# A change to a kernel

A Trainium2 kernel in raw Bass. Each change is traced through the code before it is run; then its result is given, and at the end why.

## The inputs

From the reference program:

~~~python
D_MODEL = 1024
BATCH = 1
SEQ = 512
DEPTH = 1
N_MEM = 256
ROPE_THETA = 500000.0
Q_BLOCK = 128
NEG_INF = -1e30
LN_EPS = 1e-5
RMS_EPS = 1e-6
DIFF_HEADS = 4
DIFF_QK_DIM = 64
DIFF_V_DIM = 128
DIFF_ROT_DIM = DIFF_QK_DIM // 4
MLA_HEADS = 4
MLA_Q_RANK = 256
MLA_KV_RANK = 128
MLA_NOPE_DIM = 128
MLA_ROPE_DIM = 64
MLA_V_DIM = 128
MIX_WIDTH = DIFF_HEADS * DIFF_V_DIM + MLA_HEADS * MLA_V_DIM
DIFF_Q_COLS = DIFF_HEADS * 2 * DIFF_QK_DIM
DIFF_K_COLS = DIFF_HEADS * 2 * DIFF_QK_DIM
DIFF_V_COLS = DIFF_HEADS * DIFF_V_DIM
IN_COLS = DIFF_Q_COLS + DIFF_K_COLS + DIFF_V_COLS + MLA_Q_RANK + MLA_KV_RANK + MLA_ROPE_DIM
IN_SPLITS = (DIFF_Q_COLS,
             DIFF_Q_COLS + DIFF_K_COLS,
             DIFF_Q_COLS + DIFF_K_COLS + DIFF_V_COLS,
             DIFF_Q_COLS + DIFF_K_COLS + DIFF_V_COLS + MLA_Q_RANK,
             DIFF_Q_COLS + DIFF_K_COLS + DIFF_V_COLS + MLA_Q_RANK + MLA_KV_RANK)
MEM_HEADS = 4
MEM_HEAD_DIM = 128
N_EXPERTS = 64
TOP_K = 8
~~~

The reference program's inputs, by name, type and shape:

~~~text
x: float32 [1, 512, 1024]
mem: float32 [1, 256, 1024]
positions: int32 [1, 512]
w_in: float32 [1, 1024, 1984]
lam_q1: float32 [1, 64]
lam_k1: float32 [1, 64]
lam_q2: float32 [1, 64]
lam_k2: float32 [1, 64]
diff_subln_g: float32 [1, 128]
mla_q_norm_g: float32 [1, 256]
mla_w_uq: float32 [1, 256, 768]
mla_kv_norm_g: float32 [1, 128]
mla_w_ukv: float32 [1, 128, 1024]
mla_out_norm_g: float32 [1, 128]
w_o: float32 [1, 1024, 1024]
ln1_g: float32 [1, 1024]
ln1_b: float32 [1, 1024]
mem_w_q: float32 [1, 1024, 512]
mem_w_k: float32 [1, 1024, 512]
mem_w_v: float32 [1, 1024, 512]
mem_w_o: float32 [1, 512, 1024]
ln2_g: float32 [1, 1024]
ln2_b: float32 [1, 1024]
router_w: float32 [1, 1024, 64]
router_bias: float32 [1, 64]
exp_w_gate: float32 [1, 64, 1024, 256]
exp_w_up: float32 [1, 64, 1024, 256]
exp_w_down: float32 [1, 64, 256, 1024]
sh_w_gate: float32 [1, 1024, 256]
sh_w_up: float32 [1, 1024, 256]
sh_w_down: float32 [1, 256, 1024]
ln3_g: float32 [1, 1024]
ln3_b: float32 [1, 1024]
~~~

## The kernel

This version passes the check below. Parts that the changes do not touch are left out, as marked.

~~~python
import math
from contextlib import ExitStack
import concourse.bass as bass
import numpy as np
from concourse import mybir
F32 = mybir.dt.float32
BF16 = mybir.dt.bfloat16
I32 = mybir.dt.int32
U32 = mybir.dt.uint32
ALU = mybir.AluOpType
ACT = mybir.ActivationFunctionType
AX = mybir.AxisListType
P = 128
SEQ = 512
D = 1024
NT = SEQ // P
NC = D // P
N_MEM = 256
IN_COLS = 1984
LAT = 1536
THETA = 500000.0
ROT_D = 16
ROT_M = 64
HD = 4
QK_D = 64
NOPE = 128
ROPE = 64
N_EXP = 64
F_EXP = 256
N_GRP = 8
TOPK_GRP = 4
TOP_K = 8
ROUTED_SCALE = 2.5
ALPHA = 2.0 ** 0.25
LAM_INIT = 0.8 - 0.6 * math.exp(-0.3 * 0)
LN_EPS = 1e-5
RMS_EPS = 1e-6
# ... lines 38 to 48 stand in the diff
MAX_EXTRA = 39
SLOTS_N = 4
LAST_TURNS = 3
EXTRA_TURNS = MAX_EXTRA // 3
OWNERS = (MAX_EXTRA + 3) // 4
FINAL_ROWS_AT = NT + OWNERS + 2
NO_ROW = 2 * SEQ * TOP_K
SLOT = 3 * NC * F_EXP
PE_TERMS = [(0, 5), (0, 4), (0, 1), (1, 5), (1, 4), (1, 1)] + [(2, k) for k in (5, 4, 3, 2, 1)] + [(3, k) for k in (3, 2, 1)]
DVE_TERMS = [(t, k) for t in range(NT) for k in (7, 6)] + [(3, 5), (3, 4)] + [
    (t, k) for t in (0, 1) for k in (3, 2)]
POOL_TILES = (0, 1, 2)
def whole(slot):
    return ((slice(0, P), slot),)
def halves(a, b):
    return (slice(0, 64), a), (slice(64, P), b)
LONG = [whole(0), whole(0), whole(1), halves(2, 3)]
PLAIN = [whole(0), whole(1), halves(2, 3)]
SPLIT = [halves(0, 1), halves(2, 3)]
ROUNDS = 3
FIXED_TURNS = [SPLIT, SPLIT] + ROUNDS * [LONG, PLAIN, PLAIN] + [LONG]
FINAL_TURNS = [SPLIT]
LAST0 = len(FIXED_TURNS)
FIXED_ITEMS = [(k, parts) for k, items in enumerate(FIXED_TURNS) for parts in items]
LAST_ITEMS = [(0, parts) for parts in PLAIN]
FINAL_ITEMS = [(k, parts) for k, items in enumerate(FINAL_TURNS) for parts in items]
N_LAST = len(LAST_ITEMS)
N_FINAL = len(FINAL_ITEMS)
LAST_ITEM0 = len(FIXED_ITEMS)
EXTRA_COL = LAST_ITEM0 + LAST_TURNS * N_LAST
FINAL_COL = EXTRA_COL + MAX_EXTRA
LIST_COLS = FINAL_COL + N_FINAL
EXTRA_ROW = LAST0 - 1 + LAST_TURNS
FINAL_ROW = EXTRA_ROW + EXTRA_TURNS
FETCH_ROWS = FINAL_ROW + len(FINAL_TURNS)
RANKS = [(4, 4, 8, [(20, 4)]), (4, 2, 12, [(20, 4)]), (12, 2, 16, [(20, 3), (6, 2), (2, 2)]),
         (6, 2, 2 * LAST_ITEM0, [(6, 3), (2, 2)]),
         (8, 1, 14, [(20, 4), (1, 2)]), (12, 1, 20, [(20, 3), (6, 2), (1, 2)]),
         (6, 1, 2 * LAST_ITEM0 + 4, [(6, 3), (1, 2)]), (4, 1, 4, [(1, 4)]), (4, 1, 2 * FINAL_COL, [(1, 4)]),
         (4, 1, 0, [(1, 4)])]
SECOND_RANK = 52
class Chain:
    def __init__(self, eng, sem):
        self.eng, self.sem, self.n = eng, sem, 0
    def __call__(self, ins):
# ... lines 94 to 99 left out
def build(nc, x, mem, positions, w_in, lam_q1, lam_k1, lam_q2, lam_k2, diff_subln_g, mla_q_norm_g,
# ... lines 101 to 106 left out
    with ctx:
# ... lines 108 to 161 left out
        banks = [ctx.enter_context(nc.psum_tensor(f"bank{i}", [P, 512], F32)) for i in range(8)]
# ... lines 163 to 204 left out
        PF = PR[:, :, :].rearrange("p t n -> p (t n)")
# ... lines 206 to 209 left out
        XGT = [PF[:, 3072 + i * 1024:4096 + i * 1024].rearrange("p (c n) -> p c n", c=NC) for i in range(3)]
# ... lines 211 to 262 left out
        dve_step, act_step = sem("dve_step"), sem("act_step")
# ... lines 264 to 271 left out
        pt_done, pt_copied, o_done, o_copied = sem("pt_done"), sem("pt_copied"), sem("o_done"), sem("o_copied")
# ... lines 273 to 294 left out
        first_turned, xt_first = sem("first_item_transposed"), sem("first_item_copied")
# ... lines 296 to 318 left out
        AT_GROUP = {g: j for j, g in enumerate(FRONT)}
# ... lines 320 to 328 left out
        UNIT = {unit: u for u, unit in enumerate(UNITS)}
        EVENTS = []
        for u, (at, unit) in enumerate(timed):
# ... lines 332 to 334 left out
        for t in range(NT):
            b = 8 * t
            EVENTS += [(b + 8.6, "norm_heads", t), (b + OUT0 + 1.1, "ln1_half", t), (b + LN1A, "ln1_stats", t),
                       (b + LN1Z, "ln1_z", t), (OUT2_AT[t][0] + 0.1, "ln2_half", t), (OUT2_AT[t][2], "ln2_stats", t)]
            EVENTS += [(b + HTA + 0.2 + 0.3 * i, "ln1_affine", (t, i)) for i in range(4)]
            if t < NT - 1:
                EVENTS += [(OUT2_AT[t][3], "ln2_z", t)]
                EVENTS += [(OUT2_AT[t][3] + 0.2 + 0.3 * i, "ln2_affine", (t, i)) for i in range(4)]
            else:
                EVENTS += [(OUT2_AT[t][2] + 0.05, "ln2_rows", t), (OUT2_AT[t][3], "ln2_bias", t)]
            for at, job, part in ([(b + 9.5, ("mixT", t, g), None) for g in range(2)]
                                  + [(b + OUT0 + i * 2 + k, ("out", t, i), k) for i in range(2) for k in range(2)]
                                  + [(b + HTA, ("hT", t, g), None) for g in range(2)]
                                  + [(b + QCA + 0.5 * k, ("qc", t), k) for k in range(2)]
                                  + [(b + M2T, ("mix2T", t), None)]
                                  + [(OUT2_AT[t][i], ("out2", t, i), None) for i in range(2)]
                                  + [(H2T_AT[t], ("h2T", t, g), None) for g in range(2)]):
                EVENTS.append((at, "aux", (job, part)))
        EVENTS += [(LOGITS_AT[k], "aux", (("logits", k), None)) for k in range(2)]
        mem_parts = [(job, part) for job in (("kmem", 1), ("vmem", 0), ("vmem", 1)) for part in range(PARTS[job[0]])]
        EVENTS += [(MEM_AT[i], "aux", arg) for i, arg in enumerate(mem_parts)]
        EVENTS.sort(key=lambda e: e[0])
        for what in ("scores", "transpose", "values"):
            assert UNITS == [e[2] for e in EVENTS if e[1] == what]
        def last_part(job, part):
            return part is None or part == PARTS[job[0]] - 1
        JOBS = [e[2][0] for e in EVENTS if e[1] == "aux" and last_part(*e[2])]
        JOB = {job: j for j, job in enumerate(JOBS)}
        assert [e[2][0] for e in EVENTS if e[1] == "aux" and e[2][1] in (None, 0)] == JOBS
        def job_on_dve(job):
            return job[0] in ("out", "out2") or (job[0] in ("hT", "h2T") and job[2] == 1)
        def job_copied(eng, job):
            j, same = JOB[job], job_on_dve(job)
            n = sum(job_on_dve(i) == same for i in JOBS[:j + 1])
            eng.wait_ge(aux_dve if same else aux_act, n)
        POW, col = {}, 0
        asks = [("lat", t) for t in range(NT)]
        for _, what, arg in EVENTS:
            if what == "values" and arg[0] == "m" and arg[2] == HD - 1:
                asks.append(("mix", arg[1]))
            elif what in ("ln1_stats", "ln2_stats"):
                asks.append((what[:3], arg))
        asks += [("ln3", t) for t in range(NT)]
        for name in asks:
            width = {"lat": 2, "mix": 8}.get(name[0], 1)
            POW[name] = (len(POW), col, width)
            col += width
        SHIFTS = [name for name in POW if name[0] == "ln1" or name[0] == "ln2" and name[1] < NT - 1]
        def shift(name):
            at = 2 + 4 * (name[0] == "ln2")
            return SHIFTS.index(name), MV[:, at:at + 1]
        def power(name):
            n, c, w = POW[name]
            return n, POWB[:, c:c + w]
        STEP0, s = [], 0
        for kind, _, _ in UNITS:
            STEP0.append(s)
            s += 2 if kind == "d" else 1
        UNIT_OF_STEP = [u for u, (k, _, _) in enumerate(UNITS) for _ in range(2 if k == "d" else 1)]
        def steps(u):
            return range(STEP0[u], STEP0[u] + (2 if UNITS[u][0] == "d" else 1))
# ... lines 396 to 401 stand in the diff
            four = bank[:, :].rearrange("p (c n) -> p c n", c=4)
            if g[0] == "xT":
                copy(AT[:, 4 * g[2]:4 * g[2] + 4, g[1] * P:(g[1] + 1) * P], four, None)
            elif g[0] == "proj":
                c0, w = BLOCKS[g[1]]
                copy(PR[:, g[2], c0:c0 + w], bank[:, 0:w], None)
            elif g[0] == "cqT":
                copy(CQT[:, g[1], :], bank[:, :], gcol[:, g[1]:g[1] + 1])
            elif g[0] == "ckvT":
                copy(CKVT, bank[:, :], gcol[:, 2:3])
            elif g[0] == "kpT":
                copy(KPT, bank[:, :], None)
            elif g[0] == "qkT":
                copy((QDT if g[1] < 4 else KDT)[:, g[1] % 4, :], bank[:, :], None)
            elif g[0] == "memT":
                copy(MEMT[:, 4 * g[2]:4 * g[2] + 4, g[1] * P:(g[1] + 1) * P], four, None)
            elif g[0] == "kmem":
                copy(KMT[:, 2 * g[1]:2 * g[1] + 2, :], bank[:, :].rearrange("p (h n) -> p h n", h=2), None)
            elif g[0] == "qn":
                copy(QNT[:, g[1], :], bank[:, :], None)
            elif g[0] == "kn":
                copy(KNT[:, g[1], :], bank[:, :], None)
            elif g[0] == "vm":
                copy(VML[:, g[1], :], bank[:, :], None)
            elif g[0] == "qpT":
                copy(QPT[:, g[1], :], bank[:, :], None)
        def y_banks(b):
            return banks[2 + 2 * (b % 2):4 + 2 * (b % 2)]
        def last_start(k):
            return k * N_LAST + LAST_ITEM0
        def lag(b):
            return 1 if b == 0 else 2
        def ring(b):
            return b % 3
        def last_ring(b):
            return (LAST_ITEM0 + b) % 3
        def ring_uses(k, b):
            return b // 3
        def last_uses(k, b):
            return k * (N_LAST // 3) + (LAST_ITEM0 + b) // 3
        block = ctx.enter_context(nc.Block())
        def gate_weights(eng, b, e):
            eng.dma_start(SLOTS[b][0][:, 0, :, :], exp_w_gate[0, e, :, :].rearrange("e (p c) n -> (e p) c n", c=NC)
                          ).then_inc(gate_in[b], 16)
        def up_weights(eng, b, e):
# ... lines 447 to 455 left out
        def _(sp):
# ... lines 457 to 469 left out
            for i, g in enumerate((ln1_g, ln1_b)):
# ... lines 471 to 478 left out
            for i, g in enumerate((ln2_g, ln2_b)):
# ... lines 480 to 487 left out
            for g, w in enumerate((sh_w_gate, sh_w_up)):
# ... lines 489 to 511 left out
            for i, at in enumerate((slice(0, 6), slice(6, NC))):
# ... lines 513 to 520 left out
            def stretch(s, items, turn):
# ... lines 522 to 524 left out
                for b, (turn_no, parts) in enumerate(items):
# ... lines 526 to 601 left out
        def _(pool):
# ... lines 603 to 753 left out
            def turned(i, first=False):
                if first:
                    pool.wait_ge(xt_first, 2)
# ... lines 757 to 792 left out
        def _(act):
            act.wait_ge(const_ready, 1)
            act.activation(spare[:, :], half[:, :], ACT.Copy)
            def small_loads():
                act.wait_ge(win_in[NC - 1], 16)
                with nc.allow_non_contiguous_dma(reason="a few hundred words"):
                    act.dma_start(pos_i[:, :], positions[0, :].rearrange("(t p) -> p t", p=P)).then_inc(small_in, 16)
                    for i, v in enumerate((lam_q1, lam_k1, lam_q2, lam_k2)):
                        act.dma_start(lam_in[:, i, :], v[0:1, :].partition_broadcast(P)).then_inc(small_in, 16)
                    act.dma_start(gcol[:, 0:2], mla_q_norm_g[0, :].rearrange("(c p) -> p c", p=P)).then_inc(small_in, 16)
                    for i, v in enumerate((mla_kv_norm_g, diff_subln_g, mla_out_norm_g)):
                        act.dma_start(gcol[:, 2 + i:3 + i], v[0, :].rearrange("(p c) -> p c", c=1)).then_inc(small_in, 16)
                for i, v in enumerate((ln1_g, ln1_b)):
                    act.dma_start(ln1_col[:, i, :], v[0, :].rearrange("(p c) -> p c", c=NC)).then_inc(ln1_col_in, 16)
                act.dma_start(rbias[:, :], router_bias[0:1, :].partition_broadcast(P)).then_inc(small_in, 16)
            def copy(dst, src, s, scale=1.0):
                act.activation(dst, src, ACT.Copy, scale=scale).then_inc(s, 1)
            def drain_group(j):
                act.wait_ge(grp_done, j + 1)
                front_dest(act, j, lambda dst, src, g: copy(dst, src, grp_act, 1.0 if g is None else g))
# ... lines 813 to 836 left out
            def pt_copy(u):
# ... lines 838 to 840 left out
                copy(PTB[u % 2][:, 0:keys(u)], banks[4][:, 0:keys(u)], pt_copied)
            def copy_job(job):
# ... lines 843 to 845 left out
                if job[0] == "mixT":
                    g = job[2]
                    copy(MIXT[:, 4 * g:4 * g + 4, :], v, aux_act, gcol[:, 5 - g:6 - g])
# ... lines 849 to 854 left out
                elif job[0] == "qc":
                    copy(QCT, v, aux_act)
                elif job[0] == "mix2T":
                    copy(OCT, v, aux_act)
                elif job[0] == "kmem":
                    copy(KMT[:, 2 * job[1]:2 * job[1] + 2, :], banks[6 + j % 2][:, :].rearrange("p (h n) -> p h n", h=2),
                         aux_act)
                elif job[0] == "vmem":
                    copy(VM[:, job[1], :], banks[6 + j % 2][:, :], aux_act)
                elif job[0] == "logits":
                    t0, n = (0, NT - 1) if job[1] == 0 else (NT - 1, 1)
                    act.activation(SC[:, t0:t0 + n, :], banks[6 + j % 2][:, 0:n * N_EXP]
                                   .rearrange("p (t e) -> p t e", t=n), ACT.Sigmoid).then_inc(aux_act, 1)
                else:
                    copy(AT[:, 0:4, job[1] * P:(job[1] + 1) * P], v, aux_act)
            def normalise(name, t, done):
                n, cols = power((name, t))
                i, nm = shift((name, t))
                act.wait_ge(shift_ready, i + 1)
                act.activation(X[:, t, :], X[:, t, :], ACT.Identity, bias=nm, scale=cols).then_inc(done, 1)
            act.wait_ge(gains_ready, 1)
            for _, what, arg in EVENTS:
                if what == "ln1_z":
                    normalise("ln1", arg, ln1_z)
                elif what == "ln2_z":
                    normalise("ln2", arg, ln2_z)
                if what == "scores":
                    exps(UNIT[arg])
                elif what == "transpose":
                    pt_copy(UNIT[arg])
                elif what == "aux" and last_part(*arg) and not job_on_dve(arg[0]):
                    copy_job(arg[0])
            def silu(q, b, ago=2):
                act.wait_ge(gu_done, q + 1)
                if not isinstance(q, int) or q >= 2:
                    act.wait_ge(h_ready, q + (1 - ago))
                act.activation(SG[b % 2], banks[b % 2][:, 0:F_EXP], ACT.Silu).then_inc(silu_done, 1)
            def ht_copy(q, b, ago=2):
                act.wait_ge(ht_done, q + 1)
                if not isinstance(q, int) or q >= 2:
                    act.wait_ge(down_done, q + (1 - ago))
                copy(HT[b % 2], banks[7][:, 0:256].rearrange("p (c n) -> p c n", c=2), ht_copied)
            def y_copy(s, b, p, uses):
                act.wait_ge(down_done, s + (b + NT + 1))
                if not isinstance(uses, int) or uses:
                    act.wait_ge(y_free[p], uses * 16)
# ... lines 901 to 911 stand in the diff
                    act.dma_start(LN3[:, i, :], g[0:1, :].partition_broadcast(P)).then_inc(ln3_in, 16)
                for j, (t, k) in enumerate(PE_TERMS):
                    act.activation(DIAG[:, j, :], ident[:, :], ACT.Copy,
                                   scale=gk[:, t * TOP_K + k:t * TOP_K + k + 1]).then_inc(diag_ready, 1)
            def stretch(s, k, n, at, uses):
                for b in range(n):
                    if isinstance(s, int) and b == FINAL_ROWS_AT:
                        final_rows()
                    if b:
                        ht_copy(s + (b + NT - 1), b - 1, lag(b - 1))
                    silu(s + (b + NT), b, lag(b))
                    if b == n - 1:
                        ht_copy(s + (b + NT), b, lag(b))
                    if b:
                        y_copy(s, b - 1, at(b - 1), uses(k, b - 1))
                y_copy(s, n - 1, at(n - 1), uses(k, n - 1))
            stretch(0, 0, LAST_ITEM0, ring, ring_uses)
            act.wait_ge(counts_ready, 1)
            n_short = act.value_load(counts_i[0:1, 0:1], min_val=LAST_TURNS, max_val=LAST_TURNS + EXTRA_TURNS)
            with act.Fori(0, n_short) as k:
                stretch(last_start(k), k, N_LAST, last_ring, last_uses)
            s = last_start(n_short)
            for b in range(N_FINAL):
                silu(s + (b + NT), b, lag(b))
                ht_copy(s + (b + NT), b, lag(b))
                y_copy(s, b, last_ring(b), last_uses(n_short, b))
            act.activation(spare[:, 0:1], gk[:, 0:1], ACT.Square).then_inc(act_step, 1)
            for t in range(NT):
                act.wait_ge(mean_ready, t + 1)
                act.activation(SQZ, X[:, t, :], ACT.Square, bias=LNS[:, t, 2:3], accum_out=LNS[:, t, 3:4]
                               ).then_inc(squared, 1)
                if t in POOL_TILES:
                    n, cols = power(("ln3", t))
                    act.wait_ge(centred, t + 1)
                    act.wait_ge(pow_done, n + 1)
                    for i in range(2):
                        h = slice(i * 512, (i + 1) * 512)
                        act.activation(ZC[t][:, h], ZC[t][:, h], ACT.Copy, scale=cols).then_inc(scaled, 1)
        @block.vector
        def _(dve):
            step = Chain(dve, dve_step)
            def drain_group(j):
                dve.wait_ge(grp_done, j + 1)
                def copy(dst, src, gain):
                    if gain is None:
                        dve.tensor_copy(dst, src).then_inc(grp_dve, 1)
                    else:
                        dve.tensor_scalar(dst, src, gain, None, ALU.mult).then_inc(grp_dve, 1)
                front_dest(dve, j, copy)
            def trig_ranges():
# ... lines 962 to 964 left out
                for j, f in enumerate(freqs):
# ... lines 966 to 999 left out
            def latent_sums(t):
                copied(dve, AT_GROUP[("proj", 0, t)])
                n, cols = power(("lat", t))
                for i, (c0, w) in enumerate(((LAT, 256), (LAT + 256, 128))):
# ... lines 1004 to 1007 left out
            def latent_scale(t):
                cols = rsqrt(("lat", t))
                for i, (c0, w) in enumerate(((LAT, 256), (LAT + 256, 128))):
# ... lines 1011 to 1054 left out
                    drain_group(j)
                if FRONT[j] == ("proj", 1, 1):
                    trig_ranges()
                    lam_products()
                if FRONT[j] == ("proj", 3, 1):
                    lam_final()
                    latent_sums(0)
                    latent_sums(1)
                    head_rotation(0)
                if FRONT[j] == ("proj", 3, 2):
                    latent_sums(2)
                    for t in range(3):
                        latent_scale(t)
                    head_rotation(1)
                if FRONT[j] == ("proj", 1, 3):
                    latent_sums(3)
                    head_rotation(2)
                if FRONT[j] == ("memT", 1, 1):
                    latent_scale(3)
                    key_rotation()
                    head_rotation(3)
            def maxima(u):
                kind = UNITS[u][0]
                scale = {"d": SCALE_D, "m": SCALE_M, "x": SCALE_X}[kind]
                for s in steps(u):
                    c = slice(s % 16, s % 16 + 1)
                    dve.wait_ge(scores_done, s + 1)
                    step(dve.reduce_max(MS[:, 0, c], banks[s % 4][:, 0:keys(u)], AX.X))
                    dve.tensor_scalar(MS[:, 1, c], MS[:, 0, c], -scale, None, ALU.mult).then_inc(negmax_ready, 1)
            def probabilities(u):
                s0 = STEP0[u]
                c0 = slice(s0 % 16, s0 % 16 + 1)
                if UNITS[u][0] != "d":
                    dve.wait_ge(exp_done, s0 + 1)
                    dve.reciprocal(MS[:, 3, c0], MS[:, 2, c0]).then_inc(mixed_p, 1)
                    return
                c1 = slice((s0 + 1) % 16, (s0 + 1) % 16 + 1)
                n = keys(u)
                dve.wait_ge(exp_done, s0 + 2)
                dve.reciprocal(MS[:, 3, c0], MS[:, 2, c0]).then_inc(dve_step, 1)
                step.n += 1
                step(dve.reciprocal(MS[:, 3, c1], MS[:, 2, c1]))
                step(dve.tensor_scalar(PB[(s0 + 1) % 4][:, 0:n], PB[(s0 + 1) % 4][:, 0:n], MS[:, 3, c1],
                                       lam_sc[:, 5:6], ALU.mult, ALU.mult))
                dve.scalar_tensor_tensor(PB[s0 % 4][:, 0:n], PB[s0 % 4][:, 0:n], MS[:, 3, c0],
# ... lines 1100 to 1106 stand in the diff
                if kind == "x":
                    dve.wait_ge(mixed_p, u + 1)
                    if t and h == 0:
                        dve.wait_ge(aux_done, JOB[("mix2T", t - 1)] + 1)
                    dve.tensor_scalar(OC[:, h, :], o, r, None, ALU.mult).then_inc(o_copied, 1)
                    return
                g = h + (4 if kind == "m" else 0)
                dst = O[t % 2][:, g, :]
                if t >= 2 and g == 0:
                    dve.wait_ge(aux_done, JOB[("mixT", t - 2, 1)] + 1)
                if kind == "d":
                    step(dve.tensor_copy(dst, o))
                else:
                    dve.wait_ge(mixed_p, u + 1)
                    step(dve.tensor_scalar(dst, o, r, None, ALU.mult))
                n, cols = power(("mix", t))
                dve.tensor_tensor_reduce(out=SQ, in0=dst, in1=dst, scale=1.0 / P, scalar=RMS_EPS,
                                         op0=ALU.mult, op1=ALU.add, accum_out=cols[:, g:g + 1]).then_inc(o_copied, 1)
                dve.wait_ge(o_copied, u + 1)
                if g == 7:
                    dve.nop().then_inc(pow_asked, 1)
            def norm_heads(t):
                cols = rsqrt(("mix", t))
                v = O[t % 2]
                dve.tensor_tensor(v, v, cols.unsqueeze(2).to_broadcast([P, 8, P]), ALU.mult).then_inc(o_normed, 1)
            def norm_half(name, t, i):
                k = 2 * (name == "ln2") + i
                step(dve.bn_stats(ST[:, k, :], X[:, t, i * 512:(i + 1) * 512]))
            def norm_stats(name, t):
                norm_half(name, t, 1)
                if t:
                    dve.wait_ge(ln1_z if name == "ln1" else ln2_z, t)
                mv = MV[:, 4 * (name == "ln2"):]
                k = 2 * (name == "ln2")
                step(dve.bn_aggr(mv[:, 0:2], ST[:, k:k + 2, :]))
                step(dve.tensor_scalar(mv[:, 2:3], mv[:, 0:1], -1.0, None, ALU.mult))
                n, cols = power((name, t))
                dve.tensor_scalar(cols, mv[:, 1:2], LN_EPS, None, ALU.add).then_inc(pow_asked, 1)
            def norm_rows(name, t, rows, loaded):
                v = X[:, t, :]
                mv = MV[:, 4 * (name == "ln2"):]
                dve.wait_ge(loaded, 32)
                step(dve.scalar_tensor_tensor(v, v, mv[:, 0:1], rows[:, 0, :], ALU.subtract, ALU.mult))
            def norm_bias(name, t, rows, done):
                v = X[:, t, :]
# ... lines 1152 to 1262 left out
            for i, (tab, colm) in enumerate(((base_tab, base_col), (cap_tab, cap_col))):
# ... lines 1264 to 1315 left out
            def list_quarters():
                dve.wait_ge(list_copied, 1)
                step(dve.tensor_copy(choices, choices_f))
                dve.tensor_scalar(first_rows, choices[:, 0:1], NO_ROW | (SEQ - 1), None, ALU.bitwise_and
                                  ).then_inc(first_ready, 1)
                dve.wait_ge(lists_done, 1)
                step(dve.tensor_copy(lists, banks[6][:, 0:4 * LIST_COLS].rearrange("p (g n) -> p g n", g=4)))
                step(dve.tensor_scalar(lists[:, :, :], lists[:, :, :], NO_ROW | (SEQ - 1), 2, ALU.bitwise_and,
                                       ALU.logical_shift_left))
                dve.tensor_scalar(lists[:, :, :], lists[:, :, :], quarter[:, 0:1], None, ALU.add).then_inc(lists_ready, 1)
# ... lines 1326 to 1365 left out
            def xg_transpose(s, p, uses):
# ... lines 1367 to 1369 left out
                dve.transpose(XGT[p].rearrange("p c (g i) -> p g c i", g=4),
# ... lines 1371 to 1392 left out
            list_quarters()
# ... lines 1394 to 1434 left out
            for t in range(NT):
# ... lines 1436 to 1438 left out
                for i, h in enumerate(half_row):
# ... lines 1440 to 1458 left out
        def _(pe):
            pe.wait_ge(const_ready, 1)
            def product(out_ap, pairs):
                for c, (a, b) in enumerate(pairs):
                    last = nc.tensor.matmul(out_ap, a, b, start=(c == 0), stop=(c == len(pairs) - 1))
                return last
            def transposes(bank, blocks, width=P):
                for c, a in enumerate(blocks):
# ... lines 1467 to 1479 left out
            for c in range(NC):
# ... lines 1481 to 1483 left out
                for n, (c0, w) in enumerate(BLOCKS):
# ... lines 1485 to 1488 left out
            for j, g in list(enumerate(FRONT))[8:]:
# ... lines 1490 to 1496 left out
                if kind == "proj":
# ... lines 1498 to 1502 left out
                    last = product(bank[:, 0:w], [(AT[:, c, t * P:(t + 1) * P], WIN[:, c, c0:c0 + w]) for c in range(NC)])
# ... lines 1504 to 1517 left out
                elif kind == "kmem":
# ... lines 1519 to 1521 left out
                    for i in range(2):
                        h = 2 * g[1] + i
                        last = product(bank[:, i * N_MEM:(i + 1) * N_MEM],
                                       [(WK[:, c, h * P:(h + 1) * P], MEMT[:, c, :]) for c in range(NC)])
                elif kind == "qn":
# ... lines 1527 to 1530 left out
                    last = product(bank[:, :], [(WUQ[:, c, c0:c0 + NOPE], CQT[:, c, :]) for c in range(2)])
                elif kind == "kn":
                    copied(pe, AT_GROUP[("ckvT",)])
                    c0 = g[1] * 2 * P
                    last = product(bank[:, :], [(WUKV[:, c0:c0 + P], CKVT)])
                elif kind == "vm":
                    v = WUKV.rearrange("p (h k n) -> p h k n", h=HD, k=2)[:, :, 1, :]
                    last = product(bank[:, :], [(CKVT[:, g[1] * P:(g[1] + 1) * P], v)])
                elif kind == "qp":
# ... lines 1540 to 1543 left out
                    last = product(bank[:, 0:HD * ROPE], [(CQT[:, c, g[1] * P:(g[1] + 1) * P], v[:, c, :, NOPE:NOPE + ROPE])
# ... lines 1545 to 1554 left out
            def scores(u):
                kind, t, h = UNITS[u]
                q = slice(t * P, (t + 1) * P)
                n = keys(u)
                if kind == "x" and h == 0:
                    job_copied(pe, ("qc", t))
                if kind == "d":
                    s0 = STEP0[u]
                    if s0 >= 4:
                        pe.wait_ge(exp_done, s0 - 3)
                    if s0 >= 3:
                        pe.wait_ge(exp_done, s0 - 2)
                    for k in range(2):
                        r = slice(k * QK_D, (k + 1) * QK_D)
                        nc.tensor.matmul(banks[(s0 + k) % 4][:, 0:n], QDT[r, h, q], KDT[r, h, 0:n], start=True, stop=False,
                                         skip_group_check=True)
                    for k in range(2):
                        nc.tensor.matmul(banks[(s0 + k) % 4][:, n - P:n], identb[:, :], maskb[:, :], start=False, stop=True,
                                         skip_group_check=True).then_inc(scores_done, 1)
                    return
                s = STEP0[u]
                if s >= 4:
                    pe.wait_ge(exp_done, s - 3)
                bank = banks[s % 4]
                if kind == "m":
                    r = slice((h % 2) * ROPE, (h % 2 + 1) * ROPE)
                    pairs = [(QNT[:, h, q], KNT[:, h, 0:n]), (QPT[r, h // 2, q], KPT[r, 0:n])]
                else:
                    pairs = [(QCT[:, h, :], KMT[:, h, :])]
                for c, (a, b) in enumerate(pairs):
                    last = nc.tensor.matmul(bank[:, 0:n], a, b, start=(c == 0),
                                            stop=(kind == "x"), skip_group_check=True)
                if kind != "x":
                    last = nc.tensor.matmul(bank[:, n - P:n], identb[:, :], maskb[:, :], start=False, stop=True,
                                            skip_group_check=True)
                last.then_inc(scores_done, 1)
            def p_transposes(u):
                if UNITS[u][0] == "d":
                    pe.wait_ge(mixed_p, u + 1)
                else:
                    pe.wait_ge(exp_done, STEP0[u] + 1)
                if u >= 1:
                    pe.wait_ge(pt_copied, u)
                p = PB[STEP0[u] % 4]
                transposes(banks[4], [p[:, c * P:(c + 1) * P] for c in range(keys(u) // P)]).then_inc(pt_done, 1)
# ... lines 1600 to 1607 stand in the diff
                elif kind == "m":
# ... lines 1609 to 1615 stand in the diff
                j = JOB[job]
                bank = banks[6 + j % 2]
                if j >= 2 and part in (None, 0):
                    job_copied(pe, JOBS[j - 2])
                if kind == "mixT":
                    pe.wait_ge(o_normed, t + 1)
                    last = transposes(bank, [O[t % 2][:, 4 * job[2] + c, :] for c in range(4)])
                elif kind == "kmem":
                    h = 2 * job[1] + part // 2
                    cols = slice((part // 2) * N_MEM, (part // 2 + 1) * N_MEM)
                    for c in range(4 * (part % 2), 4 * (part % 2) + 4):
                        last = nc.tensor.matmul(bank[:, cols], WK[:, c, h * P:(h + 1) * P], MEMT[:, c, :],
                                                start=(c == 0), stop=(c == NC - 1))
                elif kind == "vmem":
                    for c in range(2 * part, 2 * part + 2):
                        last = nc.tensor.matmul(bank[:, :], MEMT[:, c, job[1] * P:(job[1] + 1) * P], WV[:, c, :],
                                                start=(c == 0), stop=(c == NC - 1))
                elif kind == "out":
                    if part == 0:
                        for g in range(2):
                            job_copied(pe, ("mixT", t, g))
                    pe.wait_ge(wo_in[part], 16)
                    n0 = job[2] * 512
                    for c in range(4 * part, 4 * part + 4):
                        last = nc.tensor.matmul(bank[:, :], MIXT[:, c, :], WO[:, c, n0:n0 + 512],
                                                start=(c == 0), stop=(c == NC - 1))
                elif kind in ("hT", "h2T"):
                    if kind == "hT":
                        pe.wait_ge(ln1_z, t + 1)
                    elif t < NT - 1:
                        pe.wait_ge(ln2_done, 2 * (t + 1))
                    else:
                        pe.wait_ge(ln2_last, 1)
                    v = X[:, t, :].rearrange("p (m c) -> p c m", c=NC)
                    last = transposes(bank, [v[:, 4 * job[2] + c, :] for c in range(4)])
                elif kind == "qc":
                    if part == 0:
                        for g in range(2):
                            job_copied(pe, ("hT", t, g))
                        pe.wait_ge(wq_in, 16)
                    for h in (2 * part, 2 * part + 1):
                        last = product(bank[:, h * P:(h + 1) * P],
                                       [(WQ[:, c, h * P:(h + 1) * P], H1T[:, c, :]) for c in range(NC)])
                elif kind == "mix2T":
                    pe.wait_ge(o_copied, UNIT[("x", t, HD - 1)] + 1)
                    last = transposes(bank, [OC[:, c, :] for c in range(4)])
                elif kind == "out2":
# ... lines 1663 to 1665 left out
                    last = product(bank[:, :], [(OCT[:, c, :], WO2[:, c, n0:n0 + 512]) for c in range(4)])
                elif kind == "logits":
                    pe.wait_ge(rw_in, 16)
                    t0, n = (0, NT - 1) if job[1] == 0 else (NT - 1, 1)
                    for t in range(t0, t0 + n):
                        for g in range(2):
                            job_copied(pe, ("h2T", t, g))
                        last = product(bank[:, (t - t0) * N_EXP:(t - t0 + 1) * N_EXP],
# ... lines 1674 to 1689 left out
            def h_transpose(q, b):
                pe.wait_ge(h_ready, q + 1)
                if not isinstance(q, int) or q >= 1:
                    pe.wait_ge(ht_copied, q)
                v = HS[b % 2].rearrange("p (m c) -> p c m", c=2)
                transposes(banks[7], [v[:, c, :] for c in range(2)]).then_inc(ht_done, 1)
            def down_half(i, b, w):
                return product(y_banks(b)[i][:, :], [(HT[b % 2][:, c, :], w[:, c, i * 512:(i + 1) * 512])
                                                    for c in range(2)])
            def down(q, b, w):
                pe.wait_ge(ht_copied, q + 1)
                down_half(0, b, w)
                down_half(1, b, w).then_inc(down_done, 1)
            def shared_gate_up(t, between={}):
                if t >= 2:
                    pe.wait_ge(h_ready, t - 1)
                for c in range(NC):
                    last = nc.tensor.matmul(banks[t % 2][:, :], AT[:, c, t * P:(t + 1) * P], SHARED[0][:, :, c, :],
                                            start=(c == 0), stop=(c == NC - 1))
                    if c in between:
                        between[c]()
                last.then_inc(gu_done, 1)
            pe.wait_ge(sh_in, 48)
            def rank_products():
                pe.wait_ge(sel_ready, 1)
                for t in range(NT):
                    pairs = [(beforeb[:, :], selb[:, t, :])] + [(onesb[:, :], selb[:, k, :]) for k in range(t)]
                    product(banks[5][:, t * N_EXP:(t + 1) * N_EXP], pairs)
                product(banks[5][:, NT * N_EXP:(NT + 1) * N_EXP], [(onesb[:, :], selb[:, k, :]) for k in range(NT)])
                product(banks[5][0:N_EXP, 320:321], [(selb[:, k, :], onesb[:, 0:1]) for k in range(NT)]
                        ).then_inc(rank_done, 1)
            def order_products():
                pe.wait_ge(order_asked, 1)
                for i in range(3):
                    last = nc.tensor.matmul(banks[6][:, i * N_EXP:(i + 1) * N_EXP],
                                            (e_colb if i == 2 else onesb)[0:N_EXP, :], permb[:, i, :], start=True, stop=True)
                last.then_inc(order_ready, 1)
            def list_products():
                pe.wait_ge(onehots_ready, 1)
                product(banks[6][:, 0:2 * LIST_COLS],
                        [(PLACE1[:, j, :], ITEM1[:, j, :, :].rearrange("p v n -> p (v n)")) for j in range(NT * TOP_K)]
                        ).then_inc(list_done, 1)
            def list_quarters():
                pe.wait_ge(list_copied, 1)
                pe.wait_ge(quarters_ready, 1)
                for g in range(4):
                    last = nc.tensor.matmul(banks[6][:, g * LIST_COLS:(g + 1) * LIST_COLS],
                                            QUARTER1[:, g, :, :].rearrange("p q i -> p (q i)"), choices_f,
                                            start=True, stop=True)
                last.then_inc(lists_done, 1)
            shared_gate_up(0)
            shared_gate_up(1, {3: rank_products, 5: lambda: h_transpose(0, 0)})
            order_products()
            down(0, 0, SHARED[1])
# ... lines 1744 to 1760 stand in the diff
                for c in range(2):
                    for r, w in parts:
                        last = nc.tensor.matmul(y_banks(b)[i][r, :], HT[b % 2][:, c, r],
                                                SLOTS[w][1][:, c, i * 512:(i + 1) * 512], start=(c == 0), stop=(c == 1))
                return last
            def fill(turn, w):
                return 1 if buffer(turn, w) in (AHEAD, BESIDE) else fills(turn, w)
            def stretch(s, items, turn, at, overlap=True):
                n = len(items)
                parts = [[(r, buffer(turn(k), w)) for r, w in p] for k, p in items]
                def slots(b):
                    return sorted({w for _, w in items[b][1]})
                def rows_free(b):
                    for w in slots(b):
                        k = turn(items[b][0])
                        pe.wait_ge(down_in[buffer(k, w)], fill(k, w) * 16)
                    free = 1 if isinstance(s, int) and b < 2 else s + (b + 2 - lag(b))
                    pe.wait_ge(y_act, free)
                    pe.wait_ge(y_dve, free)
                    pe.wait_ge(ht_copied, s + (b + NT + 1))
                for b in range(n):
                    if isinstance(s, int) and s + b == 0:
                        pe.wait_ge(xt_first, 2)
                    else:
                        pe.wait_ge(xt_dve, s + b)
                    pe.wait_ge(h_ready, s + (b + NT + 1 - lag(b)))
                    for g, (arrived, done) in enumerate(((gate_in, gate_done), (up_in, gu_done))):
                        for w in slots(b):
                            k = turn(items[b][0])
                            loads = 2 if g == 1 and buffer(k, w) == BESIDE else 1
                            pe.wait_ge(arrived[buffer(k, w)], fill(k, w) * loads * 16)
                        for c in range(NC):
                            for r, w in parts[b]:
                                last = nc.tensor.matmul(banks[b % 2][r, g * F_EXP:(g + 1) * F_EXP], XGT[at(b)][:, c, r],
                                                        gate_up_chunk(w, g, c), start=(c == 0), stop=(c == NC - 1))
                        last.then_inc(done, 1)
                        if b and g == 0 and overlap:
                            h_transpose(s + (b + NT - 1), b - 1)
                    if not overlap:
                        h_transpose(s + (b + NT), b)
                        rows_free(b)
                        rows_half(0, b, parts[b])
                        rows_half(1, b, parts[b]).then_inc(down_done, 1)
                    elif b:
                        rows_free(b - 1)
                        for i in range(2):
                            last = rows_half(i, b - 1, parts[b - 1])
                            if b == n - 1 and i == 0:
                                h_transpose(s + (b + NT), b)
# ... lines 1810 to 1869 left out
~~~

## The check

Each version is built for the chip and then run in the instruction-level simulator with its race detector on. The run must end, and the outputs must be finite and agree with the reference within bounds. A version can fail by a data race, a semaphore race, a deadlock, NaN or inf, wrong values, a read of memory that it has not written, or a refusal by the build. The simulator fills memory that was never written with NaN and refuses most reads of bytes that still belong to an earlier tile. The race detector takes semaphore waits and drains, with what follows from them, as order. Queue order serves between TensorE's matmuls and transposes, except in the row-tile case below; on another engine it does not order a compute instruction's write after an earlier compute instruction's read, whatever the distance. It also counts as data races, when nothing orders them, two engines on one PSUM bank and 32-partition quadrant, reads included; two matmuls from different row tiles of one tiling mode into one bank and quadrant; and two Pool instructions in which different Q7 cores both read or both write the same 16 partitions, the cores being counted from each operand's start partition. A wait on an engine's compute instruction covers its earlier compute instructions. Most reads of SBUF or PSUM bytes last written under another tensor's name are refused, padding included.

## Change 1, to the kernel above

~~~diff
--- before.py
+++ after.py
@@ -38,11 +38,11 @@
 SCALE_D = QK_D ** -0.5
 SCALE_M = (NOPE + ROPE) ** -0.5
 SCALE_X = 128 ** -0.5
-OUT0, LN1A, LN1Z, HTA, QCA = 10.2, 13.3, 14.6, 15.5, 16.6
+OUT0, LN1A, LN1Z, HTA, QCA = 10.2, 13.95, 14.6, 15.95, 16.6
 XU, M2T = 20.5, 25.15
 PARTS = {"kmem": 4, "vmem": 4, "out": 2, "qc": 2}
 MEM_AT = tuple(k + at for k in range(6) for at in (0.2, 0.5))
-OUT2_AT = ((27.5, 29.5, 29.7, 30.7), (38.4, 39.3, 39.6, 40.7), (43.5, 45.5, 45.7, 46.9), (51.5, 53.5, 53.7, 54.7))
+OUT2_AT = ((27.5, 29.5, 29.95, 30.7), (38.4, 39.3, 39.95, 40.7), (43.5, 45.5, 45.95, 46.9), (51.5, 53.5, 53.7, 54.7))
 H2T_AT = (46.95, 49.6, 53.8, 55.2)
 LOGITS_AT = (53.9, 55.4)
 FIRST = 4
@@ -396,6 +396,8 @@
         def keys(u):
             kind, t, _ = UNITS[u]
             return N_MEM if kind == "x" else (t + 1) * P
+        def values_of(u):
+            return banks[5][:, (u % 2) * P:(u % 2 + 1) * P]
         def front_dest(eng, j, copy):
             g = FRONT[j]
             bank = banks[j % 8]
@@ -901,11 +903,10 @@
                 copy(Y[p][:, 0:512], y_banks(b)[0][:, :], y_act)
             for q in range(NT):
                 silu(q, q)
-                if q == NT - 1:
-                    act.wait_ge(first_turned, 1)
-                    for i, bank in enumerate((banks[6], banks[0])):
-                        copy(XGT[0][:, 4 * i:4 * i + 4, :], bank[:, :].rearrange("p (c n) -> p c n", c=4), xt_first)
                 ht_copy(q, q)
+            act.wait_ge(first_turned, 1)
+            for i, bank in enumerate((banks[6], banks[0])):
+                copy(XGT[0][:, 4 * i:4 * i + 4, :], bank[:, :].rearrange("p (c n) -> p c n", c=4), xt_first)
             def final_rows():
                 act.wait_ge(counts_ready, 1)
                 for i, g in enumerate((ln3_g, ln3_b)):
@@ -1100,7 +1101,7 @@
                                          PB[(s0 + 1) % 4][:, 0:n], ALU.mult, ALU.add).then_inc(mixed_p, 1)
             def values(u):
                 kind, t, h = UNITS[u]
-                o = banks[5][:, 0:P]
+                o = values_of(u)
                 s0 = STEP0[u]
                 r = MS[:, 3, s0 % 16:s0 % 16 + 1]
                 dve.wait_ge(o_done, u + 1)
@@ -1600,8 +1601,8 @@
             def values(u):
                 kind, t, h = UNITS[u]
                 pe.wait_ge(pt_copied, u + 1)
-                if u >= 1:
-                    pe.wait_ge(o_copied, u)
+                if u >= 2:
+                    pe.wait_ge(o_copied, u - 1)
                 pt = PTB[u % 2]
                 if kind == "d":
                     v = [PR[:, c, 1024 + h * P:1024 + (h + 1) * P] for c in range(t + 1)]
@@ -1609,7 +1610,7 @@
                     v = [VML[:, c, h * P:(h + 1) * P] for c in range(t + 1)]
                 else:
                     v = [VM[:, c, h * P:(h + 1) * P] for c in range(2)]
-                product(banks[5][:, 0:P],
+                product(values_of(u),
                         [(pt[:, c * P:(c + 1) * P], b) for c, b in enumerate(v)]).then_inc(o_done, 1)
             def aux_job(job, part):
                 kind, t = job[:2]
@@ -1744,17 +1745,18 @@
             shared_gate_up(2, {5: lambda: h_transpose(1, 1)})
             pe.wait_ge(ranks_used, 1)
             down(1, 1, SHARED[1])
-            shared_gate_up(3, {4: list_products, 5: list_quarters})
+            shared_gate_up(3, {NC - 1: list_products})
             h_transpose(2, 2)
+            list_quarters()
             pe.wait_ge(sh_added, 2)
             down(2, 2, SHARED[1])
+            h_transpose(3, 3)
             pe.wait_ge(first_in, 16)
             pe.wait_ge(lists_ready, 1)
             pe.wait_ge(h_ready, NT - 1)
             v = XG[0].rearrange("p (m c) -> p c m", c=NC)
             transposes(banks[6], [v[:, c, :] for c in range(4)])
             transposes(banks[0], [v[:, 4 + c, :] for c in range(4)]).then_inc(first_turned, 1)
-            h_transpose(3, 3)
             pe.wait_ge(sh_added, 4)
             down(3, 3, SHARED[1])
             def rows_half(i, b, parts):
~~~

### Trace

1. Hunks in order.
 - Constants: `LN1A` 13.3 to 13.95, `HTA` 15.5 to 15.95, and the third entries of `OUT2_AT` for tiles 0 to 2. These are sort keys of `EVENTS`.
 - New `values_of(u)`: bank 5, columns 0:128 for even u, 128:256 for odd u.
 - ACT: the two `xt_first` copies (banks 6 and 0 into `XGT[0]`) move from between `silu(3)` and `ht_copy(3)` to after the loop.
 - DVE `values`: the source becomes `values_of(u)`.
 - PE `values`: the wait `o_copied >= u` for u >= 1 becomes `o_copied >= u - 1` for u >= 2, and the destination becomes `values_of(u)`.
 - PE tail: `list_products` moves from c=4 to c=7, `list_quarters` from c=5 to after `h_transpose(2, 2)`, and `h_transpose(3, 3)` to before the `XG[0]` transposes.

2. Constants. `ln1_stats` moves from b+13.3 to b+13.95, still after `ln1_half` at b+11.3 and before `ln1_z` at b+14.6. The `hT` job and the affine parts move together, to b+15.95 and b+16.15 onward; `qc` at b+16.6 stays after `hT`. For `ln2_stats`, 29.95 lies between 29.5 and 30.7, 39.95 between 39.3 and 40.7, and 45.95 between 45.5 and 46.9. `POW`, `JOBS` and `JOB` are computed from the sorted list, so ticket numbers follow the new order. The consumer loop for `POW` requests is partly left out; the printed numbering is consistent.

3. Shapes of `values_of`. Each half is [128, 128] fp32, 512 bytes, so both fit in the 2 KiB bank. Each `product` starts its own group and finishes it before the next on the PE queue, so one group's clearing of the written bits does not break the other: the Trainium skill's PSUM page says only bits are cleared, while data stays. Values are therefore intact. `values_of` is defined beside `keys`, before use, and is visible to both engine functions. Both sides use the same parity. The addresses close.

4. Engines on bank 5. DVE reads it in `values(u)`: `step(dve.tensor_copy(dst, o))` or `dve.tensor_scalar(..., o, r, ...)`, followed later by `.then_inc(o_copied, 1)`. PE writes it in `product(values_of(u), ...)`. By hand:
 - u=0: PE writes columns 0:128; DVE reads after `o_done >= 1`.
 - u=1: PE writes columns 128:256 with no `o_copied` wait; DVE may be reading columns 0:128.
 - u=6: PE waits `o_copied >= 5`, which covers units 0 to 4. Unit 5's DVE read, columns 128:256, is not covered.
 - Last u=n-1: `o_copied >= n-2` leaves unit n-2 uncovered.
 The halves are disjoint bytes but one bank and the same four quadrants. The Trainium skill's PSUM page says TensorE writes and VectorE accesses on one bank and quadrant collide even at disjoint columns, and must be ordered by bank. The check counts this pair as a data race.

5. Does another wait order PE's write of unit u after DVE's read of unit u-1? The remaining wait is `pe.wait_ge(pt_copied, u + 1)`. That ACT copy follows `pt_done`, hence `p_transposes(u)`.
 - Kind "d": `p_transposes` waits `mixed_p >= u + 1`, raised by DVE `probabilities(u)`. If that follows `values(u-1)` in DVE's order, the mixed_p wait covers the read. So "d" units, u=1 perhaps among them, may be closed indirectly.
 - Kinds "m" and "x": `p_transposes` waits only `exp_done >= STEP0[u] + 1`. That exp needs DVE's `maxima(u)` through `negmax_ready`, and nothing from `probabilities(u)`. So the DVE point reached through that exp is `maxima(u)`.

6. Is `maxima(u)` after `values(u-1)` on DVE? The lines that set unit times and the DVE event loop are left out. Printed evidence: four score banks, four `PB` buffers and the wait `exp_done >= s - 3` show scores running ahead of values, and `norm_heads` for tile t sits at 8t+8.6, just after the values of that tile's eighth unit. If scores of unit u sit near time u, values of u-1 come a fraction of a unit later, so `maxima(u)` precedes `values(u-1)` and covers nothing of it. The exact times are unprinted, so this is strong rather than certain.

7. Other PE waits between. `scores(u+1)` for "m" waits `exp_done >= s - 3`, an older unit. `transposes` waits `pt_copied >= u`, an ACT copy made before values(u-1) runs on PE. An auxiliary job with `job_copied` on a DVE-drained bank could cover one unit, but not every consecutive pair of four "m" units in each tile. The replaced line `pe.wait_ge(o_copied, u)` was the direct order, and no printed line takes its place.

8. `xt_first` move. PE now runs `h_transpose(3, 3)` (waits `h_ready >= 4`, `ht_copied >= 3`), then the transposes into banks 6 and 0, then `down(3)` (waits `ht_copied >= 4`). ACT runs `silu(3)`, `ht_copy(3)` (waits `ht_done >= 4` and `down_done >= 2`), then waits `first_turned`. No cycle appears between PE and ACT. Bank 0 was last filled by gate-up 2, and `h_ready` is past it; bank 6 is covered by `lists_ready`.

9. List moves. `list_products` emits after c=7, and `last.then_inc(gu_done, 1)` still belongs to the c=7 gate-up matmul, since the nested `last` is local. `h_transpose(2, 2)` now waits `h_ready >= 3` before PE issues `list_quarters`. A cycle would need DVE to place h(2) after its own `list_quarters`, which waits `lists_done`; those DVE lines are left out, so no finding rests there.

10. Weighing. The tail reorder shows no printed fault. Bank 5 is now written by PE for unit u while DVE may read unit u-1, with nothing printed ordering the two for "m" and "x" units. That occurs in the attention section, before the tail. The forecast is a data race by PSUM bank conflict; the remaining doubt is the unprinted DVE order.

Verdict before the run: it fails with a data race (chance of passing: 10 in 100).

### Result

The version failed with a data race.

~~~text
PsumBankConflict: PSUM bank conflict (core 0): PE WRITE(bank5) and the earlier DVE READ(bank5) both use PSUM bank 5, partitions 0-31, and nothing orders them: the earlier instruction is DVE instruction #182 and engine PE is only synchronized with DVE instructions through #181.
Prior Instruction I-3090 : DVE TensorCopy wait:S[o_done]>=1 out=[dt.float32@act_transposed_set+128:[[4096, 128], [1, 128]]] in=[dt.float32@bank5_set:[[512, 128], [1, 128]]]  update:S[dve_step]++1
Current Instruction I-5241 :  PE Matmult wait:S[pt_copied]>=2 out=[dt.float32@bank5_set+128:[[512, 128], [1, 128]]] in=[dt.float32@expert_slots_set+9728:[[24576, 128], [1, 128]], dt.float32@proj_set+4480:[[7936, 128], [1, 128]]] start_tensor_calc=True stop_tensor_calc=True tile_size=(128, 128) tile_position=(0, 0)  update:S[o_done]++1
~~~

## Trying a fix

Step 4 found this. `o_done>=1` marks DVE's read of unit 0, and `pt_copied>=2` marks PE's write of unit 1, which reaches bank 5 at `+128`. PE covers DVE only through #181, not #182. A repair can supply `o_copied >= u`; no bank is spare.

~~~diff
--- before.py
+++ after.py
@@ -1602,6 +1602,6 @@
                 kind, t, h = UNITS[u]
                 pe.wait_ge(pt_copied, u + 1)
-                if u >= 2:
-                    pe.wait_ge(o_copied, u - 1)
+                if u >= 1:
+                    pe.wait_ge(o_copied, u)
                 pt = PTB[u % 2]
                 if kind == "d":
~~~

For every u from 1 on, `o_copied >= u` follows DVE's read of unit u-1, so bank 5 passes whole between DVE and PE while the two halves and the moved events stay. The wait stood there before the change with the same counts, so it should add no cycle. The remaining risk is the tail: `list_quarters` now follows `h_transpose(2, 2)`, and a left-out DVE order that asks for the lists before h(2) would deadlock. That seems less likely than a pass. Chance of passing: 82 in 100.

The patched version passed the check.

The run confirms that `o_copied >= u` orders bank 5, and the deadlock feared at the tail did not appear; the patched version was not run on a chip. The patch cures the fault. It gives up the overlap of PE's values with DVE's read of the unit before, so the two halves of `values_of` no longer serve any overlap. The event times and the tail order stay.

## Why change 1 failed

Order is owed per bank and 32-partition quadrant, as the check and the Trainium skill's PSUM page state, so disjoint columns do not help. Before the change, `pe.wait_ge(o_copied, u)` protected the bank: `o_copied` is raised after the DVE read of unit u-1.

A chip would be harmed if the two overlap: the page measured PSUM_COLLISION for a TensorE write against a VectorE access even at disjoint columns. That overlap was not run.

The trace in hindsight. The trace's forecast of a data race was right. Steps 4 and 5 decided it: one bank under both halves, and an m-kind wait chain that does not reach `values(u-1)`. Step 5's "waits only `exp_done`" leaves out the `pt_copied >= u` wait of `p_transposes`; step 7 supplies it and shows that it does not help. Unit 1, which step 5 left open as a possible "d" unit, is likely kind "m": the operand `expert_slots_set+9728` is in `VML`, not in `PR` as a "d" unit's values are, and start and stop in one matmul exclude "x". Step 6 rested on left-out event times and called itself strong rather than certain; the message agrees with it for u=1. The patched version keeps the new constants and the tail order, so what steps 2 and 9 left open because of left-out lines is settled in the simulator, and the tail order of step 8 held there.

To carry over. When a PSUM tile is double-buffered by columns inside one bank and the release wait is relaxed by one use, check that something else still orders the writing engine after the other engine's read of that bank and quadrant.
